# A change to a kernel

A Trainium2 kernel in raw Bass. Each change is traced through the code before it is run; then its result is given, and at the end why.

## The inputs

From the reference program:

~~~python
D_MODEL = 2048
BATCH = 1
SEQ = 256
DEPTH = 1
N_MIXERS = 4
HEAD_DIM = 128
N_HEADS = D_MODEL // HEAD_DIM
Q_BLOCK = 128
EPS = 1e-6
FOX_FGATE_BIAS = 2.0
MLA_Q_RANK = 512
MLA_KV_RANK = 512
MLA_NOPE = 128
MLA_ROPE = 64
MLA_V = 128
ROPE_THETA = 10000.0
SGU_CHUNK = 128
SGU_WIDTH = D_MODEL
SGU_GROUP_DIM = 128
SGU_GROUPS = SGU_WIDTH // SGU_GROUP_DIM
D_FF = 5632
CONV_WIDTH = 3
CHUNK = 64
HG_HEADS = 8
HG_DK = 128
HG_DV = 128
HG_WIDTH = HG_HEADS * HG_DV
AT_HEADS = 16
AT_DH = 64
AT_WIDTH = AT_HEADS * AT_DH
LEFT_CHUNKS = 8
BAND = (LEFT_CHUNKS + 1) * CHUNK
REL_CLIP = 256
N_REL = 2 * REL_CLIP + 1
D_FF_2 = 4 * D_MODEL
N_BRANCH = 2
D_IN = 4 * HG_WIDTH + 3 * AT_WIDTH + N_BRANCH * D_MODEL
SPLIT_POINTS = (HG_WIDTH, 2 * HG_WIDTH, 3 * HG_WIDTH, 4 * HG_WIDTH,
                4 * HG_WIDTH + AT_WIDTH, 4 * HG_WIDTH + 2 * AT_WIDTH, 4 * HG_WIDTH + 3 * AT_WIDTH)
_drawn_inputs = setup_inputs
def setup_inputs(seed=0):
    out = dict(first_inputs(seed))
    for name, value in second_inputs(seed + 1).items():
        if name != "x":
            out[name + "_2"] = value
    return out
def setup_inputs(seed=0):
    import zlib
    import numpy as np
    out = dict(_drawn_inputs(seed))
    spreads = {}
    factors = {'ffn_conv_b': 7.111,
     'hg_norm_w_2': 25.502,
     'rel_bias_2': 24.554,
     'norm_mix_w_2': 6.469,
     'norm_mlp_w_2': 16.437,
     'norm_final_w_2': 7.393}
    for name, (base, spread) in spreads.items():
        noise = np.random.default_rng([zlib.crc32(name.encode()), seed]).standard_normal(out[name].shape)
        drawn = base * np.exp(spread * noise) if base else spread * noise
        out[name] = __import__('jax').numpy.asarray(drawn.astype(out[name].dtype))
    for name, factor in factors.items():
        out[name] = (out[name] * factor).astype(out[name].dtype)
    return out
~~~

## The kernel

This version passes the check below. Parts that the changes do not touch are left out, as marked.

~~~python
from contextlib import ExitStack
import numpy as np
import concourse.bass as bass
from concourse import mybir
ALU = mybir.AluOpType
ACT = mybir.ActivationFunctionType
AX_X, AX_XY = mybir.AxisListType.X, mybir.AxisListType.XY
F32 = mybir.dt.float32
F32R = mybir.dt.float32r
U8 = mybir.dt.uint8
P = 128
T = 256
TT = T // P
# ... lines 14 to 17 left out
CW = 512
JT = CW // P
RING = 4
AHEAD = RING - 1
SLOT_K = 2
SPC = KT // SLOT_K
NCH = D // CW
FOX_H = 16
GROUPS = FOX_H // JT
# ... lines 27 to 33 left out
REL = 256
# ... lines 35 to 37 left out
C_ID, C_CAUSAL, C_BAND, C_END = 0, 128, 384, 640
# ... lines 39 to 63 left out
        self.start, self.per = self.n, per
# ... lines 65 to 68 left out
def build_program(nc, a, out):
    with ExitStack() as ctx:
        def sb(name, shape, dt=F32):
            return ctx.enter_context(nc.sbuf_tensor(name, shape, dt))
        def sem(name):
            return ctx.enter_context(nc.semaphore(name))
        raw = sb("raw", [P, RING, SLOT_K * CW])
        w_hi = sb("w_hi", [P, RING, SLOT_K * CW], F32R)
        w_lo = sb("w_lo", [P, RING, SLOT_K * CW], F32R)
        A_hi, A_lo = sb("A_hi", [P, KT, T], F32R), sb("A_lo", [P, KT, T], F32R)
        B_hi, B_lo = sb("B_hi", [P, KT, T], F32R), sb("B_lo", [P, KT, T], F32R)
        C_hi, C_lo = sb("C_hi", [P, JT, T], F32R), sb("C_lo", [P, JT, T], F32R)
# ... lines 81 to 90 left out
        ident = const[:, C_ID:C_ID + P]
# ... lines 92 to 111 left out
        acc = ctx.enter_context(nc.psum_tensor("acc", [P, 8, CW], F32))
        BK = [(0, 1), (2, 3), (4, 5), (6, 7)]
        D1_BANKS, D1_TURN, D1_LAST = [BK[2], BK[3], BK[2], BK[3]], [BK[0], BK[3], BK[1], BK[0]], [BK[3], BK[0], BK[1], BK[3]]
        D2_BANKS, D2_LAST = [BK[1], BK[2], BK[3], BK[1]], [BK[0], BK[2], BK[3], BK[1]]
        turn_ps = acc[:, 4:6, :].rearrange("p b c -> p (b c)")
        pair3 = acc[:, 6:8, :].rearrange("p b c -> p (b c)")
        landed = [sem(f"landed{i}") for i in range(RING)]
        w_hi_ready, w_lo_ready, slot_done = sem("w_hi_ready"), sem("w_lo_ready"), sem("slot_done")
# ... lines 120 to 134 left out
        squares, sums, rstd_ready = sem("squares"), sem("sums"), sem("rstd_ready")
# ... lines 136 to 164 left out
        def rounds(slots):
            assert slots % RING == 0
            return slots // RING
# ... lines 168 to 170 left out
        B3 = rounds(2 * SPC + NCH * JT // SLOT_K)
# ... lines 172 to 176 left out
        B7 = rounds(SPC + NCH * JT // SLOT_K)
# ... lines 178 to 223 left out
        def fox_steps(p, last=False):
            begun = (3, 5, 7, 9)
            after = {"mix": 4, "turn_p": 2, "score": 0, "turn_qk": -1} if last else \
# ... lines 227 to 231 left out
        qT, kT = unit(4)[:, 0:T], unit(4)[:, T:2 * T]
        cum = unit(5)[0:FOX_H, 0:T]
        logf = unit(5)[:, 2 * T:2 * T + TT * FOX_H].rearrange("p (t c) -> p t c", t=TT)
        until = unit(5)[:, 3 * T:4 * T]
        fw_raw = unit(6)[:, 0:256]
        f_lin = unit(6)[0:2 * FOX_H, 320:320 + T]
# ... lines 238 to 253 left out
        biased = scratch[:, 4:6, :].rearrange("p u c -> p (u c)").rearrange("p (h t) -> p h t", t=T)
        rel_rows = scratch[:, 11:13, :].rearrange("p u c -> p (u c)").rearrange("p (h t) -> p h t", t=T)
        q2T, k2T = unit(6)[:, 0:T], unit(6)[:, T:2 * T]
# ... lines 257 to 282 left out
        def in_turn(w):
            return w.rearrange("p (h n) -> p n h", h=2)
        def columns(o):
            return o.rearrange("p (n h) -> p n h", h=2)
        def in_order(o):
            return o.rearrange("p (n h) -> p h n", h=2)
        def halved(v):
            return v.rearrange("p (h n) -> p h n", h=2)
        @block.sync
        def _(sp):
            x = a["x"].rearrange("b (t p) d -> p (b t) d", p=P)
            def load(R, p, w, row, col, wait=True):
                ring = p % RING
                if wait:
                    sp.wait_ge(w_lo_ready, RING * R + p - AHEAD)
                src = w[row:row + SLOT_K * P, bass.ds(col, CW)].rearrange("(k p) n -> p k n", p=P)
                sp.dma_start(raw[:, ring, :].rearrange("p (k n) -> p k n", k=SLOT_K), src).then_inc(landed[ring], 16)
            def fox_body(R, g, first=False):
                for k in range(3):
                    for s in range(SPC):
                        p = k * SPC + s
                        if first and p == 0:
                            first_loads()
                            continue
                        if first and p < NCH:
                            load(R, p, a["w1"], s * SLOT_K * P, g * CW + k * D, wait=False)
                            c = slice(p * CW, (p + 1) * CW)
                            sp.dma_start(resid[:, :, c], x[:, :, c]).then_inc(x_in[p], 16)
                            continue
                        load(R, p, a["w1"], s * SLOT_K * P, g * CW + k * D)
            def first_loads():
                h = CW // 2
                sp.dma_start(resid[:, :, 0:h], x[:, :, 0:h]).then_inc(x_early, 16)
                sp.dma_start(raw[:, 0, 0:CW], a["w1"][0:P, 0:CW]).then_inc(w_early, 16)
                sp.dma_start(raw[:, 0, CW:2 * CW], a["w1"][P:2 * P, 0:CW]).then_inc(landed[0], 16)
                sp.dma_start(resid[:, :, h:CW], x[:, :, h:CW]).then_inc(x_in[0], 16)
            fox_body(R1, 0, first=True)
            with sp.Fori(1, GROUPS) as g:
                fox_body(R1 + F1 * g, g)
            for p, (c, k) in enumerate(OUT1):
                load(R2, p, a["wo1"], k * SLOT_K * P, c * CW)
            def ups1(R, i):
                for k in range(2):
                    for s in range(SPC):
                        load(R, k * SPC + s, a["up1"], s * SLOT_K * P, i * CW + k * D_FF)
            def downs(R, p0, w, i):
                for n in range(NCH):
                    for s in range(JT // SLOT_K):
                        rows = w[bass.ds(i * CW + s * SLOT_K * P, SLOT_K * P), n * CW:(n + 1) * CW]
                        p = p0 + n * (JT // SLOT_K) + s
                        sp.wait_ge(w_lo_ready, RING * R + p - AHEAD)
                        sp.dma_start(raw[:, p % RING, :].rearrange("p (k n) -> p k n", k=SLOT_K),
                                     rows.rearrange("(k p) n -> p k n", p=P)).then_inc(landed[p % RING], 16)
            ups1(R3, 0)
            with sp.Fori(1, FFN1) as i:
                R = R3 + U1 + B3 * (i - 1)
                ups1(R, i)
                downs(R, 2 * SPC, a["down1"], i - 1)
            downs(R4 - 2, 0, a["down1"], FFN1 - 1)
            for c, col in enumerate(Z2_COL):
                for s in range(SPC):
                    load(R4, c * SPC + s, a["w2"], s * SLOT_K * P, col)
            for n in range(NCH):
                for s in range(SPC):
                    w, r = (a["wa"], s) if s < SPC // 2 else (a["wb"], s - SPC // 2)
                    load(R5, n * SPC + s, w, r * SLOT_K * P, n * CW)
            for n in range(NCH):
                for s in range(SPC):
                    load(R6, n * SPC + s, a["wo2"], s * SLOT_K * P, n * CW)
            def ups2(R, i):
                for s in range(SPC):
                    load(R, s, a["up2"], s * SLOT_K * P, i * CW)
            ups2(R7, 0)
            with sp.Fori(1, FFN2) as i:
                R = R7 + U2 + B7 * (i - 1)
                ups2(R, i)
                downs(R, SPC, a["down2"], i - 1)
            downs(R_END - 2, 0, a["down2"], FFN2 - 1)
            o = out.rearrange("b (t p) d -> p (b t) d", p=P)
            for t in range(TT):
                for n in range(2):
                    for c, scaled in ((n, scaled_act), (2 + n, scaled_dve)):
                        v = slice(c * CW, (c + 1) * CW)
                        sp.wait_ge(scaled, 2 * t + n + 1)
                        sp.dma_start(o[:, t, v], resid[:, t, v]).then_inc(out_sent, 16)
            sp.wait_ge(out_sent, TT * NCH * 16)
        @block.tensor
        def _(pe):
            def gemm(R, p, hi, lo, kp, banks, first, last, late=None, half=None):
                pe.wait_ge(w_lo_ready, RING * R + p + 1)
                ring = p % RING
                for t in range(TT):
                    if late and t == 1:
                        pe.wait_ge(*late)
                    for kk in range(SLOT_K):
                        kt = kp * SLOT_K + kk
                        wh, wl = (in_turn(w[:, ring, kk * CW:(kk + 1) * CW]) for w in (w_hi, w_lo))
                        o, ts = columns(acc[:, banks[t], :]), slice(t * P, (t + 1) * P)
                        pe.matmul(o, hi[:, kt, ts], wh, start=first and kk == 0, stop=False)
                        pe.matmul(o, hi[:, kt, ts], wl, start=False, stop=False)
                        m = pe.matmul(o, lo[:, kt, ts], wh, start=False, stop=last and kk == SLOT_K - 1)
                    if half and t == 0:
                        m.then_inc(half, 1)
                m.then_inc(slot_done, 1)
            def turn(src, n):
                pe.wait_ge(turn_act, n)
                pe.wait_ge(turn_dve, n)
                for j in range(JT):
                    for t in range(TT):
                        m = pe.transpose(turn_ps[:, j * T + t * P:j * T + (t + 1) * P], src(t, j), ident)
                m.then_inc(turned, 1)
            def halves(u):
                return lambda t, j: u[:, t * CW + j * P:t * CW + (j + 1) * P]
            def chunk_of_resid(c):
                return lambda t, j: resid[:, t, c * CW + j * P:c * CW + (j + 1) * P]
            def turn_pair(j0, done):
                for j in (j0, j0 + 1):
                    for t in range(TT):
                        m = pe.transpose(acc[:, 4 + j, t * P:(t + 1) * P], chunk_of_resid(0)(t, j), ident)
                m.then_inc(done, 1)
            def turn_tabs():
                pe.wait_ge(tab_in, 16)
                for k, (rows, col) in enumerate([(G_END, 0)] + [(88, P * (1 + k)) for k in range(4)]):
                    m = pe.transpose(acc[:, 6 + k // 4, (col % CW):(col % CW) + rows], tabs[0:rows, k, :],
                                     ident[0:rows, 0:rows])
                m.then_inc(tabs_turned, 1)
            def gemm_first():
                for kk in range(SLOT_K):
                    pe.wait_ge(early_hi, kk + 1)
                    pe.wait_ge((w0_hi, w_hi_ready)[kk], 1)
                    wh, wl = (in_turn(w[:, 0, kk * CW:(kk + 1) * CW]) for w in (w_hi, w_lo))
                    o = [columns(acc[:, b, :]) for b in BK[0]]
                    for t in range(TT):
                        pe.matmul(o[t], A_hi[:, kk, t * P:(t + 1) * P], wh, start=kk == 0, stop=False)
                    pe.wait_ge((w0_lo, w_lo_ready)[kk], 1)
                    for t in range(TT):
                        pe.matmul(o[t], A_hi[:, kk, t * P:(t + 1) * P], wl, start=False, stop=False)
                    pe.wait_ge(early_lo, kk + 1)
                    for t in range(TT):
                        m = pe.matmul(o[t], A_lo[:, kk, t * P:(t + 1) * P], wh, start=False, stop=False)
                    if kk == 0:
                        pe.wait_ge(x_in[0], 16)
                        turn_pair(2, turned)
                m.then_inc(slot_done, 1)
            pe.wait_ge(ident_in, 16)
            pe.wait_ge(mix_in, 16)
            pe.transpose(acc[:, 3, 0:KT], mix_rows, ident[0:KT, 0:KT]).then_inc(mix_turned, 1)
            def first_steps(p):
                if p == 0:
                    pe.wait_ge(x_early, 16)
                    turn_pair(0, early_turned)
                if p == 1:
                    pe.wait_ge(turn_dve, TN_X + 1)
                if p in (1, 2, 3):
                    pe.wait_ge(x_in[p], 16)
                    turn(chunk_of_resid(p), TN_X + p)
                if p in (2, 4):
                    pe.wait_ge(turn_dve, TN_X + 1 + p // 2)
                if p == 4:
                    turn_tabs()
                if p == 6:
                    pe.wait_ge(turn_dve, NCH)
                if p == 9:
                    pe.wait_ge(f_lo, 1)
                    pe.wait_ge(tabs_kept, 1)
                    o = acc[0:2 * FOX_H, 6, 0:T]
                    for kt in range(KT):
                        pe.matmul(o, fw[:, kt, :], A_hi[:, kt, :], start=kt == 0, stop=False)
                        m = pe.matmul(o, fw[:, kt, :], A_lo[:, kt, :], start=False, stop=kt == KT - 1)
                    m.then_inc(f_turned, 1)
                if p == 11:
                    pe.wait_ge(f_kept, 1)
                    for t in range(TT):
                        m = pe.transpose(acc[:, 6, T + 2 * t * FOX_H:T + 2 * (t + 1) * FOX_H],
                                         f_lin[:, t * P:(t + 1) * P], ident[0:2 * FOX_H, 0:2 * FOX_H])
                    m.then_inc(f_turned, 1)
                if p == 2 * SPC:
                    cumulate()
            def cumulate():
                pe.wait_ge(log_f, 1)
                pe.wait_ge(late_in, 16)
                pe.matmul(acc[0:FOX_H, 7, 0:T], logf[:, 0, :], until, start=True, stop=False)
                pe.matmul(acc[0:FOX_H, 7, P:T], logf[:, 1, :], until[:, 0:P], start=False, stop=True).then_inc(cum_turned, 1)
            def scores(n, q, k):
                pe.wait_ge(masked, n)
                for t in range(TT):
                    o = acc[:, 6, t * P:t * P + (t + 1) * P]
                    m = pe.matmul(o, q[:, t * P:(t + 1) * P], k[:, 0:(t + 1) * P], start=True, stop=True)
                m.then_inc(scored, 1)
            def pair_scores(n):
                pe.wait_ge(masked, n)
                for t, u in ((0, 0), (1, 1), (1, 0), (0, 1)):
                    r = slice(u * AT_D, (u + 1) * AT_D)
                    o = acc[:, (6, 4)[u], t * P:t * P + (t + 1) * P]
# ... lines 477 to 480 left out
            def turn_probs(n, buf):
                pe.wait_ge(probs, n + 1)
                pe.wait_ge(probs_kept, n)
                for c in range(3):
                    m = pe.transpose(acc[:, 7, c * P:(c + 1) * P], prob[:, buf, c * P:(c + 1) * P], ident)
                m.then_inc(probs_turned, 1)
            def fox_step(kind, g, j):
# ... lines 488 to 493 left out
                if kind == "mix":
# ... lines 495 to 498 left out
                    pe.matmul(acc[:, 5, 0:T], v(0, j), pT[:, 0, 0:T], start=True, stop=False)
                    pe.matmul(acc[:, 5, P:T], v(1, j), pT[:, 0, T:T + P], start=False, stop=True).then_inc(mixed, 1)
            def fox_pass(R, g, first=False):
                for p in range(3 * SPC):
# ... lines 503 to 507 left out
                    c, s = divmod(p, SPC)
                    late = None
                    if s == 0 and c == 0 and not first:
                        pe.wait_ge(z1_first, 3 * g)
                        late = z1_out, 3 * g
# ... lines 513 to 517 left out
                    gemm(R, p, A_hi, A_lo, s, BK[c % 2], s == 0, s == SPC - 1, late, z1_half if s == SPC - 1 else None)
# ... lines 519 to 522 left out
            for p, (c, k) in enumerate(OUT1):
                for kind, j in fox_steps(p, last=True):
                    fox_step(kind, GROUPS - 1, j)
                late = None
                if k == 0:
                    if c == 0:
                        pe.wait_ge(z1_first, 3 * GROUPS)
                        late = z1_out, 3 * GROUPS
# ... lines 531 to 536 left out
                gemm(R2, p, B_hi, B_lo, k, BK[c % 2], k == 0, k == SPC - 1, late)
            def ups1(R, i, first=False):
                for p in range(2 * SPC):
                    c, s = divmod(p, SPC)
# ... lines 541 to 551 left out
            def downs(R, p0, banks, free, ready, steps=None, operand=(C_hi, C_lo)):
                for q in range(2 * NCH):
                    n, s = divmod(q, 2)
# ... lines 555 to 560 left out
                    gemm(R, p0 + q, *operand, s, banks[n], s == 0, s == 1)
            ups1(R3, 0, first=True)
            def pass1(R, i, banks=D1_BANKS, steps=None):
# ... lines 564 to 566 left out
                downs(R, 2 * SPC, banks, [None, None, third, fourth], (gated, i), steps)
# ... lines 568 to 583 left out
            def level(g, k):
                n = (LEVELS + 1) * g + k
                o = turn_ps if k % 2 == 0 else pair3
# ... lines 587 to 593 left out
                if k == LEVELS:
                    z = Z[k % 2]
                    for j in range(JT):
                        m = pe.matmul(o[:, j * P:(j + 1) * P], z[:, j * T:j * T + P], z[:, j * T + P:(j + 1) * T],
                                      start=True, stop=True)
                else:
# ... lines 600 to 603 left out
                    for b in range(2 * JT):
                        if h < P // 4:
                            for r in range(0, P, 32):
                                c, x = slice(b * P + r, b * P + r + 32), o[r:r + 32, b * P + r:b * P + r + 32]
# ... lines 608 to 610 left out
                        for r in range(0, P, 2 * h):
                            early = slice(b * P + r, b * P + r + h)
                            later = slice(b * P + r + h, b * P + r + 2 * h)
# ... lines 614 to 627 left out
            def at_step(kind, g, j):
# ... lines 629 to 636 left out
                if kind == "mix" and j % 2 == 1:
# ... lines 638 to 640 left out
                    heads = [(slice(u * AT_D, (u + 1) * AT_D), (j - 1 + u) * AT_D) for u in range(2)]
                    for u, (r, d) in enumerate(heads):
                        pe.matmul(acc[r, 5, 0:T], v2[:, d:d + AT_D], pT[:, u, 0:T], start=True, stop=False)
                    for u, (r, d) in enumerate(heads):
                        m = pe.matmul(acc[r, 5, P:T], v2[:, CW + d:CW + d + AT_D], pT[:, u, T:T + P],
                                      start=False, stop=True)
                    m.then_inc(mixed, 2)
            for p in range(Z2 * SPC):
                c, s = divmod(p, SPC)
# ... lines 650 to 669 left out
            for p in range(NCH * SPC):
                n, s = divmod(p, SPC)
# ... lines 672 to 680 left out
            for p in range(NCH * SPC):
                n, s = divmod(p, SPC)
# ... lines 683 to 707 left out
            def downs2(R, p0, i, operand, banks=D2_BANKS):
                downs(R, p0, banks, [None, None, None, (down2_out, 4 * i - 3)], (up2_lo, i), None, operand)
# ... lines 710 to 717 left out
            def last_downs():
# ... lines 719 to 723 left out
                for t in range(TT):
                    for q in range(H, 2 * NCH):
                        if t == 0:
                            pe.wait_ge(w_lo_ready, RING * (R_END - 2) + q + 1)
                        o, ts = columns(acc[:, D2_LAST[q // 2][t], :]), slice(t * P, (t + 1) * P)
                        for kk in range(SLOT_K):
                            wh, wl = (in_turn(w[:, q % RING, kk * CW:(kk + 1) * CW]) for w in (w_hi, w_lo))
                            kt, last = q % 2 * SLOT_K + kk, q % 2 == 1 and kk == SLOT_K - 1
                            pe.matmul(o, A_hi[:, kt, ts], wh, start=q % 2 == 0 and kk == 0, stop=False)
                            pe.matmul(o, A_hi[:, kt, ts], wl, start=False, stop=False)
                            m = pe.matmul(o, A_lo[:, kt, ts], wh, start=False, stop=last)
# ... lines 735 to 738 left out
        def _(act):
            chain = Chain(act, act_self)
            def split(R, p):
                q = p + AHEAD
                act.wait_ge(landed[q % RING], 16 * (R + q // RING + 1))
                if not (isinstance(R, int) and R + q // RING == 0):
                    act.wait_ge(slot_done, RING * R + p)
                act.activation(w_hi[:, q % RING, :], raw[:, q % RING, :], ACT.Copy).then_inc(w_hi_ready, 1)
            def evacuate(dst, banks, scale, after, done, func=ACT.Copy, half=None, first=None, blocks=False):
                for t in range(TT):
                    if half and t == 0:
                        act.wait_ge(*half)
                    elif not half and t == 0 or half and t == 1:
                        act.wait_ge(slot_done, after)
                    if blocks:
                        m = evacuate_blocks(dst, t, banks[t], scale)
                    else:
                        m = act.activation(halved(dst[:, t * CW:(t + 1) * CW]), in_order(acc[:, banks[t], :]), func,
# ... lines 757 to 760 left out
            def evacuate_blocks(dst, t, bank, scale, func=ACT.Copy):
                for h in range(2):
                    src = in_order(acc[:, bank, :])[:, h, :].rearrange("p (j b q) -> p j b q", j=JT // 2, b=4)
                    m = act.activation(by_block(dst, t)[:, h * JT // 2:(h + 1) * JT // 2], src, func, scale=scale[:, t:t + 1])
# ... lines 765 to 773 left out
            def operand(n, hi, kt, g=None):
                act.wait_ge(turned, on_pe(n + 1))
                if g is None:
                    m = act.activation(hi[:, kt:kt + JT, :].rearrange("p k t -> p (k t)"), turn_ps, ACT.Copy)
                else:
                    for j in range(JT):
                        m = act.activation(hi[:, kt + j, :], turn_ps[:, j * T:(j + 1) * T], ACT.Copy,
                                           scale=gain[:, g + kt + j:g + kt + j + 1])
                m.then_inc(turn_act, 1)
            def operand_back(n, src, hi, kt, g=None):
                nth = BY_BLOCK.index(n)
                act.wait_ge(half_back, 64 * (nth + 1))
                if g is not None:
                    for j in range(JT):
                        v = src.rearrange("p (a j e) -> p j a e", a=4, j=JT)[:, j]
                        m = act.activation(v, v, ACT.Copy, scale=gain[:, g + kt + j:g + kt + j + 1])
                    chain.link(m)
                act.activation(in_tokens(hi[:, kt:kt + JT, :]), from_quads(src), ACT.Copy).then_inc(turn_act, 1)
# ... lines 792 to 798 left out
            def keep_probs(n, u=0):
                act.wait_ge(probs_turned, n + 1)
                act.wait_ge(mixed, n - u)
                act.activation(pT[:, u, :], acc[:, 7, 0:3 * P], ACT.Copy).then_inc(probs_kept, 1)
            def keep_mix(n, nth, dst):
                act.wait_ge(mixed, n + 1)
                act.activation(dst, acc[:, 5, 0:T].unsqueeze(1), ACT.Copy).then_inc(mixed_hi, 1)
            act.dma_start(ident, a["const"][:, C_ID:C_ID + P]).then_inc(ident_in, 16)
            act.dma_start(mix_rows, a["rows"][0:KT, :]).then_inc(mix_in, 16)
            act.wait_ge(mix_turned, 1)
            chain.link(act.activation(gain[:, G_MIX:G_MIX + KT], acc[:, 3, 0:KT], ACT.Copy))
            def early_operand(j):
                return act.activation(A_hi[:, j, :], acc[:, 4 + j, 0:T], ACT.Copy,
                                      scale=gain[:, G_MIX + j:G_MIX + j + 1])
            def early_split(kk):
                v = slice(kk * CW, (kk + 1) * CW)
                return act.activation(w_hi[:, 0, v], raw[:, 0, v], ACT.Copy)
# ... lines 816 to 821 left out
            early_split(1).then_inc(w_hi_ready, 1)
# ... lines 823 to 829 left out
            def keep_tabs():
                act.wait_ge(tabs_turned, 1)
                act.activation(gain[:, KT:G_END], acc[:, 6, KT:G_END], ACT.Copy)
                act.activation(conv[:, 0:3, :], acc[:, 6, P:4 * P].rearrange("p (k c) -> p k c", k=3)[:, :, 0:88], ACT.Copy)
                chain.link(act.activation(conv[:, 3, :], acc[:, 7, 0:88], ACT.Copy))
                act.activation(fq_scale, gain[:, G_FQ:G_FQ + 1], ACT.Copy, scale=-float(P) ** -0.5).then_inc(tabs_kept, 1)
            def first_steps(p):
# ... lines 837 to 855 left out
                if p == 9:
                    act.wait_ge(f_turned, 1)
                    act.activation(f_lin, acc[0:2 * FOX_H, 6, 0:T], ACT.Copy).then_inc(f_kept, 1)
# ... lines 859 to 878 left out
            def spread_gates(g):
                h = slice(g * JT, (g + 1) * JT)
# ... lines 881 to 896 left out
            def fox_pass(R, g, first=False):
                for p in range(3 * SPC):
# ... lines 899 to 906 left out
                    c, s = divmod(p, SPC)
                    if s == SPC - 1:
                        if not first:
                            act.wait_ge(*((mixed, JT * g) if c == 2 else (qk_block, 2 * g - 1 + c)))
                        evacuate((stage_q, stage_k, v_sb)[c], BK[c % 2], rstd, RING * R + p + 1, z1_out,
                                 half=(z1_half, 3 * g + c + 1), first=z1_first,
# ... lines 913 to 917 left out
            for p in range(NCH * SPC):
                split(R2, p)
                for kind, j in fox_steps(p, last=True):
# ... lines 921 to 933 left out
            def conv_tap(i, half, src, dst, done):
                for j in range(JT):
                    col = JT * i + j + half * (D_FF // P)
                    m = act.activation(dst[:, j * T:(j + 1) * T], src[:, j * T:(j + 1) * T], ACT.Identity,
# ... lines 938 to 951 left out
            def value_step(k, i, R):
# ... lines 953 to 959 left out
                if k == 5:
                    act.wait_ge(slot_done, RING * R)
                    gated_value(i)
            def gated_value(i, hi=C_hi):
                act.wait_ge(product, i + 1)
                act.activation(hi[:, 0:JT, :].rearrange("p k t -> p (k t)"), u_T, ACT.Copy).then_inc(gated_hi, 1)
            def last_gated(half):
                act.wait_ge(product, FFN1 + half)
                act.activation(B_hi[:, 2 * half:2 * half + 2, :].rearrange("p k t -> p (k t)"),
                               u_T[:, half * CW:(half + 1) * CW], ACT.Copy).then_inc(gated_hi, 1)
            def ups1(R, i, first=False, at=0, last=False):
                for p in range(2 * SPC):
# ... lines 972 to 982 left out
                    if last and p >= 2 * SPC - 2:
                        gate_step(p - 2 * SPC + 2, i)
                    if p % SPC == SPC - 1:
# ... lines 986 to 988 left out
                        if last and c:
                            evacuate(up_q, BK[c], rstd, RING * R + p + 1, up1_out)
                            continue
                        act.wait_ge(slot_done, RING * R + p + 1)
# ... lines 993 to 1006 left out
            ups1(R4 - 2 - B3, FFN1 - 1, last=True)
            for q in range(2 * NCH):
                split(R4 - 4, q)
                gate_step(q + 3, FFN1 - 1)
                if q == 2:
                    act.wait_ge(gated, FFN1 - 1)
                    act.wait_ge(turned, on_pe(TN_VALUE + 1))
                    conv_tap(FFN1 - 1, 1, turn_ps, u_T, turn_act)
# ... lines 1015 to 1022 left out
            def keep_z2(c):
                after = RING * R4 + SPC * (c + 1)
                banks = BK[c % 2]
                if c < 8:
                    g, k = divmod(c, 4)
# ... lines 1028 to 1033 left out
                    evacuate((stage_q, stage_k, h_v, h_g)[k], banks, rstd, after, z2_out)
# ... lines 1035 to 1038 left out
                elif 8 <= c < 11 or 14 <= c < 17:
                    g, k = divmod(c - 8, 6)
                    if k == 1 or k == 0 and g:
                        act.wait_ge(qk_sent, 16 * (2 * GROUPS + 2 * g + k))
                    if k < 2:
                        act.wait_ge(*((qk_block, 2 * GROUPS + 1 + k) if g else (half_block, BY_BLOCK.index(tn_hg(1, 1)) + 1)))
                        evacuate((stage_q, stage_k)[k], banks, rstd, after, z2_out, blocks=True)
                    else:
                        act.wait_ge(*((mixed, FOX_H + 8) if g else (turn_dve, tn_hg(1, 1) + 1)))
                        evacuate(v2, banks, rstd, after, z2_out)
                else:
# ... lines 1050 to 1059 left out
                    evacuate(unit(GATE_U[c - 11 if c < 14 else c - 14]), banks, rstd, after, z2_out)
# ... lines 1061 to 1104 left out
            for p in range(NCH * SPC):
                split(R5, p)
                n, s = divmod(p, SPC)
# ... lines 1108 to 1115 left out
            for p in range(NCH * SPC):
                split(R6, p)
                n, s = divmod(p, SPC)
# ... lines 1119 to 1127 left out
            def up2_operand(i, hi):
                act.wait_ge(up2_back, 64 * (i + 1))
                act.activation(in_tokens(hi[:, 0:JT, :]), from_quads(block_t), ACT.Copy).then_inc(up2_hi, 1)
            def ups2(R, i, first=False, at=2):
                for p in range(SPC):
# ... lines 1133 to 1139 left out
                    if not first and p == at:
                        act.wait_ge(slot_done, RING * R)
# ... lines 1142 to 1144 left out
                act.wait_ge(slot_done, RING * R + SPC)
# ... lines 1146 to 1200 left out
        def _(dve):
            chain = Chain(dve, dve_self)
            f32 = lambda ap: ap.bitcast(F32)
            def split(R, p):
                q = p + AHEAD
                dve.wait_ge(w_hi_ready, RING * R + q + 1)
                dve.tensor_tensor(w_lo[:, q % RING, :], raw[:, q % RING, :], f32(w_hi[:, q % RING, :]),
                                  ALU.subtract).then_inc(w_lo_ready, 1)
            def operand(n, hi, lo, kt, g=None):
                dve.wait_ge(turn_act, n + 1)
                if g is None:
                    m = dve.tensor_tensor(flat(lo[:, kt:kt + JT, :]), turn_ps, f32(flat(hi[:, kt:kt + JT, :])), ALU.subtract)
                else:
                    for j in range(JT):
                        m = dve.scalar_tensor_tensor(
                            out=lo[:, kt + j, :], in0=turn_ps[:, j * T:(j + 1) * T],
                            scalar=gain[:, g + kt + j:g + kt + j + 1], in1=f32(hi[:, kt + j, :]),
                            op0=ALU.mult, op1=ALU.subtract)
                m.then_inc(turn_dve, 1)
            def operand_back(n, src, hi, lo, kt):
                dve.wait_ge(turn_act, n + 1)
                dve.tensor_tensor(in_tokens(lo[:, kt:kt + JT, :]), from_quads(src), f32(in_tokens(hi[:, kt:kt + JT, :])),
                                  ALU.subtract).then_inc(turn_dve, 1)
            def half_blocks(n, x, src, ready):
# ... lines 1225 to 1228 left out
                for t in range(TT):
                    m = dve.transpose(block_columns(x, t), src(t).rearrange("p (j b q) -> p b j q", j=JT, b=4))
# ... lines 1231 to 1238 left out
            def add_chunk(c, banks, after, done):
                dve.wait_ge(slot_done, after)
                v = resid[:, :, c * CW:(c + 1) * CW].rearrange("p t (h n) -> p t h n", h=2)
                dve.tensor_tensor(v, v, acc[:, banks[0]:banks[1] + 1, :].rearrange("p t (n h) -> p t h n", h=2),
# ... lines 1243 to 1245 left out
            def mask_scores(n, buf, added, bank=6):
                dve.wait_ge(scored, n + 1)
                dve.memset(wait_slot, 0.0)
                for t in range(TT):
                    v = slice(t * P, t * P + (t + 1) * P)
                    m = dve.tensor_tensor_reduce(
                        out=prob[:, buf, v], in0=acc[:, bank, v], in1=added(t),
# ... lines 1253 to 1261 left out
            def keep_mix(nth, hi, lo):
                dve.wait_ge(mixed_hi, nth + 1)
                dve.tensor_tensor(lo, acc[:, 5, 0:T].unsqueeze(1), f32(hi), ALU.subtract).then_inc(mixed_lo, 1)
            def early_operand(j):
                dve.wait_ge(*((early_hi, j + 1) if j < 3 else (turn_act, 1)))
                return dve.scalar_tensor_tensor(
                    out=A_lo[:, j, :], in0=acc[:, 4 + j, 0:T], scalar=gain[:, G_MIX + j:G_MIX + j + 1],
                    in1=f32(A_hi[:, j, :]), op0=ALU.mult, op1=ALU.subtract)
            def early_split(kk):
                v = slice(kk * CW, (kk + 1) * CW)
                dve.wait_ge((w0_hi, w_hi_ready)[kk], 1)
                return dve.tensor_tensor(w_lo[:, 0, v], raw[:, 0, v], f32(w_hi[:, 0, v]), ALU.subtract)
# ... lines 1274 to 1276 left out
            early_split(1).then_inc(w_lo_ready, 1)
# ... lines 1278 to 1282 left out
            def first_steps(p):
# ... lines 1284 to 1303 left out
                if p == 11:
# ... lines 1305 to 1307 left out
                    for half in range(2):
                        for t in range(TT):
                            v = f_logit[:, t * FOX_H:(t + 1) * FOX_H]
                            col = T + (2 * t + half) * FOX_H
                            m = dve.scalar_tensor_tensor(out=v, in0=acc[:, 6, col:col + FOX_H], scalar=rstd[:, t:t + 1],
                                                         in1=v if half else f_bias, op0=ALU.mult, op1=ALU.add)
                        if half == 0:
# ... lines 1315 to 1321 left out
                if p == 2 * SPC:
                    dve.wait_ge(const_in, 16)
                    dve.wait_ge(cum_turned, 1)
                    dve.tensor_copy(cum, acc[0:FOX_H, 7, 0:T]).then_inc(cum_kept, 1)
# ... lines 1326 to 1383 left out
            for p in range(NCH * SPC):
                split(R2, p)
                for kind, j in fox_steps(p, last=True):
# ... lines 1387 to 1392 left out
                for m in range(NCH):
                    if p == OUT1_END[m] - 1:
                        add_chunk(m, BK[m % 2], RING * R2 + p + 1, res1_out)
# ... lines 1396 to 1400 left out
            def conv_taps(i, half, d, src, dst, js=range(JT)):
                for j in js:
                    col = JT * i + j + half * (D_FF // P)
                    v = dst[:, j * T + d:(j + 1) * T]
                    m = dve.scalar_tensor_tensor(out=v, in0=src[:, j * T:(j + 1) * T - d],
# ... lines 1406 to 1428 left out
            def gated_low(i, hi, lo):
                dve.wait_ge(gated_hi, i + 1)
                dve.tensor_tensor(flat(lo[:, 0:JT, :]), u_T, f32(flat(hi[:, 0:JT, :])), ALU.subtract).then_inc(gated, 1)
            def ups1(R, i, first=False, at=0, last=False):
                for p in range(2 * SPC):
                    split(R, p)
                    if last and p == 2 * SPC - 1:
# ... lines 1436 to 1449 left out
            def downs(R, p0, banks, done, ahead=True, steps=None, turn=None, early=None):
                for q in range(2 * NCH):
# ... lines 1452 to 1455 left out
                    if turn is not None and q == 0:
# ... lines 1457 to 1459 left out
                    if q % 2 == 1:
                        add_chunk(q // 2, banks[q // 2], RING * R + p0 + q + 1, done)
# ... lines 1462 to 1476 left out
            def half_taps(half):
                js = range(2 * half, 2 * half + 2)
                chain.link(conv_taps(FFN1 - 1, 1, 1, turn_ps, u_T, js))
                m = conv_taps(FFN1 - 1, 1, 2, turn_ps, u_T, js)
                if half == 0:
# ... lines 1482 to 1484 left out
            def half_product(half):
                if half:
                    dve.wait_ge(turn_dve, TN_VALUE + 1)
                v = slice(half * CW, (half + 1) * CW)
                dve.tensor_tensor(u_T[:, v], u_T[:, v], g_T[:, v], ALU.mult).then_inc(product, 1)
            def half_low(half):
                dve.wait_ge(gated_hi, FFN1 + half)
                k = slice(2 * half, 2 * half + 2)
                dve.tensor_tensor(flat(B_lo[:, k, :]), u_T[:, half * CW:(half + 1) * CW], f32(flat(B_hi[:, k, :])),
# ... lines 1494 to 1502 left out
            ups1(R4 - 2 - B3, FFN1 - 1, last=True)
# ... lines 1504 to 1511 left out
            def make_level(g, k):
                h = 1 << (k - 1)
                z = blocks_of(Z[k % 2], h)
                q, kk, r, e = (blocks_of(u, h) for u in (h_q, h_k, run, rest))
                if k > 1:
                    dve.wait_ge(lv_done, (LEVELS + 1) * g + k - 1)
                dve.tensor_tensor(z[:, :, 0, :], kk[:, :, 0, :], e[:, :, 0, :], ALU.mult)
# ... lines 1519 to 1525 left out
            def keep_level(g, k):
# ... lines 1527 to 1532 left out
                o = turn_ps if k % 2 == 0 else pair3
# ... lines 1534 to 1538 left out
            for p in range(Z2 * SPC):
# ... lines 1540 to 1547 left out
                if step:
# ... lines 1549 to 1555 left out
                    if kind == "turn_f":
                        dve.memset(rest, 1.0).then_inc(lv_ready, 1)
                        dve.wait_ge(turn_act, tn_hg(g, 1) + 1)
                        for j in range(JT):
                            h = g * JT + j
                            v = slice(j * T, (j + 1) * T)
# ... lines 1562 to 1597 left out
                for g, at in enumerate((AT_AT[0] - 1, AT_AT[0] + 24)):
                    if p == at:
                        dve.wait_ge(bias_in[g], 16)
                        mask = const[:, C_BAND:C_BAND + T].unsqueeze(1).to_broadcast([P, 8, T])
# ... lines 1602 to 1617 left out
            for p in range(NCH * SPC):
                split(R5, p)
                n, s = divmod(p, SPC)
# ... lines 1621 to 1624 left out
                if s % H == H - 1:
                    k = s // H
                    dve.wait_ge(gate2_sig, n + 1)
                    dve.wait_ge(slot_done, RING * R5 + p + 1)
# ... lines 1629 to 1631 left out
                    dve.tensor_tensor((stage_q, stage_k)[k].rearrange("p (t h n) -> p t h n", t=TT, h=2), g3,
                                      acc[:, 2 * k:2 * k + 2, :].rearrange("p t (n h) -> p t h n", h=2),
# ... lines 1634 to 1637 left out
            for p in range(NCH * SPC):
                split(R6, p)
                n, s = divmod(p, SPC)
# ... lines 1641 to 1648 left out
                if s == SPC - 1:
                    add_chunk(n, BK[n % 2], RING * R6 + p + 1, res2_out)
            def up2_operand(i, hi, lo):
                dve.wait_ge(up2_hi, i + 1)
                dve.tensor_tensor(in_tokens(lo[:, 0:JT, :]), from_quads(block_t), f32(in_tokens(hi[:, 0:JT, :])),
# ... lines 1654 to 1679 left out
            def gain_chunk(c):
                dve.wait_ge(squares, NCH * 4 + c + 1)
                v = slice(c * CW, (c + 1) * CW)
                dve.tensor_tensor(resid[:, :, v], resid[:, :, v], gain_out[:, v].unsqueeze(1).to_broadcast([P, TT, CW]),
                                  ALU.mult).then_inc(gained, 1)
            def add_tile(t, c):
                dve.wait_ge(tile_done, 2 * t + c - 1)
                v = halved(resid[:, t, c * CW:(c + 1) * CW])
                dve.tensor_tensor(v, v, in_order(acc[:, D2_LAST[c][t], :]), ALU.add).then_inc(last_added, 1)
            def gain_tile(t):
                dve.wait_ge(last_squared, 2 * t + 1)
                v = slice(2 * CW, 3 * CW)
# ... lines 1692 to 1711 left out
            for q in range(NCH):
                split(R_END - 2, q)
                if q % 2 == 1:
                    add_chunk(q // 2, D2_LAST[q // 2], RING * (R_END - 2) + q + 1, down2_out)
# ... lines 1716 to 1729 left out
        def _(pool):
# ... lines 1731 to 1806 left out
            def load_bias(g):
                rel = a["rel"]
                src = bass.AP(tensor=rel.tensor, offset=rel[8 * g:8 * g + 1, REL - P + 1:REL - P + 2].offset,
                              ap=[[1, P], [2 * REL + 1, 8], [1, T]])
                pool.dma_start(rel_rows, src).then_inc(bias_in[g], 16)
# ... lines 1812 to 1856 left out
def kernel(**inputs):
# ... lines 1858 to 1882 left out
    out = nc.dram_tensor("out_h", (1, T, D), F32, kind="ExternalOutput").ap()
# ... lines 1884 to 1886 left out
~~~

## The check

Each version is built for the chip and then run in the instruction-level simulator with its race detector on. The run must end, and the outputs must be finite and agree with the reference within bounds. A version can fail by a data race, a semaphore race, a deadlock, NaN or inf, wrong values, a read of memory that it has not written, or a refusal by the build. The simulator fills memory that was never written with NaN and refuses most reads of bytes that still belong to an earlier tile.

## Change 1, to the kernel above

~~~diff
--- before.py
+++ after.py
@@ -387,9 +387,13 @@
             def turn(src, n):
                 pe.wait_ge(turn_act, n)
                 pe.wait_ge(turn_dve, n)
-                for j in range(JT):
-                    for t in range(TT):
-                        m = pe.transpose(turn_ps[:, j * T + t * P:j * T + (t + 1) * P], src(t, j), ident)
+                for swap in range(2):
+                    for i in range(2 * TT):
+                        j, t = divmod(i, TT)
+                        for h in ((0, 1), (1, 0))[swap]:
+                            k = j + 2 * (h ^ swap)
+                            r, c = slice(h * P // 2, (h + 1) * P // 2), k * T + t * P + h * P // 2
+                            m = pe.transpose(turn_ps[:, c:c + P // 2], src(t, k)[r, :], ident[r, r])
                 m.then_inc(turned, 1)
             def halves(u):
                 return lambda t, j: u[:, t * CW + j * P:t * CW + (j + 1) * P]
~~~

### Trace

1. The diff has one hunk, in `turn` on the tensor engine. Eight 128-row transposes become sixteen 64-row ones, `turn_ps[:, c:c + P // 2]` from `src(t, k)[r, :]` with `ident[r, r]`. The waits on `turn_act` and `turn_dve` stay, as does the single `m.then_inc(turned, 1)`. The PSUM involved is `acc[:, 4:6, :]`, banks 4 and 5.

2. Is every block still written once? With JT = 4 and TT = 2, `i` runs 0..3, giving (j, t) = (0,0), (0,1), (1,0), (1,1). For swap 0, h = 0 gives k = j and h = 1 gives k = j + 2. For swap 1, h = 1 gives k = j and h = 0 gives k = j + 2. All four k, both t and both h occur once.

3. Are the values right? `h * P // 2` is 0 or 64. The first trip has r = 0:64 and c = 0, so columns 0..63 receive the first 64 tokens. A middle trip, swap 0, i = 2, h = 1, has k = 3, t = 0, c = 768 + 64 = 832, the second half of block (3, 0). The last, swap 1, i = 3, h = 0, has k = 3, t = 1, c = 768 + 128 = 896, so it ends at column 960, while 960..1023 came from swap 0. The diagonal square `ident[64:128, 64:128]` is itself an identity. The numbers agree with the old result.

4. Are the operands legal? Input and identity start on the same partition, 0 or 64, both allowed row positions. The output starts at partition 0 and has 128 partitions and 64 fp32 columns. `turn_tabs` already transposes fewer than 128 rows with a cut `ident`. No output crosses the bank edge at column 512.

5. Could clearing written-bits lose data? Transposes accumulate nothing here, and the Trainium skill's PSUM page says a first matmul clears bits and not data. Columns written earlier in the bank stand.

6. Does the lone increment cover all sixteen? The Trainium skill's TensorE page states that matmuls end in program order and that one increment on the last tile's matmul is sound. Readers waiting on `turned` therefore see finished data.

7. Which row tile writes which bank? Blocks k = 0, 1 lie in bank 4, and k = 2, 3 in bank 5. In swap 0, rows 0:64 write bank 4 and rows 64:128 write bank 5. In swap 1, rows 64:128 write bank 4 and rows 0:64 write bank 5. Within one swap the two row tiles keep separate banks; across the two swaps both tiles write both banks, on all four quadrants.

8. Is the crossing ordered? Around the boundary the queue holds (h0, bank 4), (h1, bank 5), (h1, bank 4), (h0, bank 5). No wait, semaphore or full-row matmul stands between the swaps. The reversed order `((0, 1), (1, 0))[swap]` keeps opposite-tile writes to one bank from being adjacent: one instruction lies between them. Adjacent h1 transposes share rows, and matmuls start and end in order, which argues that (h0, bank 4) is finished before (h1, bank 4) writes.

9. That argument rests on timing and not on synchronization. The Trainium skill's PSUM page says different row tiles cannot access one bank at the same time, that the hardware does not arbitrate, and that software must synchronize them; two such writes of one tiling mode in one bank and quadrant raise a collision. Between (h0, bank 4) and (h1, bank 4) nothing shares rows with both, since the transpose between them uses only rows 64:128. The same holds for bank 5, with only h1 work between the pair.

10. How do nearby passing lines treat row tiles? `pair_scores` uses `(6, 4)[u]`, so each row tile owns a bank. No printed line lets two row tiles share a bank and quadrant without a wait.

11. Are neighbours outside `turn` disturbed? The earlier turns' readers of banks 4 and 5 are held by the same two waits, and a later `turn` waits on both consumers again. The crossing inside the function remains the only new exposure.

12. Values, shapes, coverage and completion hold. The one exposed place is the unsynchronized swap of banks between row tiles, softened by in-order start and end. The forecast is a reported PSUM conflict between those writes, held with limited confidence; should the in-order completion be accepted as ordering, the version would pass.

Verdict before the run: it fails with a data race (chance of passing: 45 in 100).

### Result

The version failed with a data race.

~~~text
PsumBankConflict: PSUM bank conflict (core 0): PE WRITE(acc) and the earlier PE WRITE(acc) both use PSUM bank 4, partitions 0-31, and nothing orders them: the earlier instruction is PE instruction #28 and engine PE is only synchronized with PE instructions through #15. PSUM collision: two Tensor Engine matmuls from different row tiles (stationary operands at SBUF partitions 0 and 64, tiling mode 64x128) write the same PSUM bank quadrant (partitions 0-127 and 0-127) without ordering. The PE array runs different row tiles of one tiling mode concurrently; on trn2 this is NRT error 1004 (PSUM_COLLISION) at 4 or more fp32 columns per matmul and silently wrong sums at 1-2 columns.
Prior Instruction I-1343 :  PE Matmult out=[dt.float32@acc_set+2432:[[4096, 128], [1, 64]]] in=[dt.float32@const_set:[[640, 64], [1, 64]], dt.float32@resid_set+2688:[[4096, 64], [1, 128]]] start_tensor_calc=True stop_tensor_calc=True is_transpose=True tile_size=(64, 128) tile_position=(0, 0) 
Current Instruction I-1345 :  PE Matmult out=[dt.float32@acc_set+2112:[[4096, 128], [1, 64]]] in=[dt.float32@const_set+41024:[[640, 64], [1, 64]], dt.float32@resid_set+262656:[[4096, 64], [1, 128]]] start_tensor_calc=True stop_tensor_calc=True is_transpose=True tile_size=(64, 128) tile_position=(64, 0) 
~~~

## Trying a fix

Steps 7 to 9 found it. PE #28 (I-1343, row tile 0, swap 0) and I-1345 (row tile 64, first of swap 1) both write bank 4; PE was synchronized only through #15. A completion wait between the swaps must supply the order, since queue order does not.

~~~diff
--- before.py
+++ after.py
@@ -134,4 +134,5 @@
         turned, turn_act, turn_dve = sem("turned"), sem("turn_act"), sem("turn_dve")
         squares, sums, rstd_ready = sem("squares"), sem("sums"), sem("rstd_ready")
+        turn_crossed = sem("turn_crossed")
         z1_out, res1_out, up1_out, down1_out = sem("z1_out"), sem("res1_out"), sem("up1_out"), sem("down1_out")
         up1_block, up1_sent, up1_back, up1_flat = sem("up1_block"), sem("up1_sent"), sem("up1_back"), sem("up1_flat")
@@ -388,5 +389,10 @@
                 pe.wait_ge(turn_act, n)
                 pe.wait_ge(turn_dve, n)
+                at = n if isinstance(n, int) else TN_VALUE
+                crossing = n - sum(b < at for b in BY_BLOCK)
                 for swap in range(2):
+                    if swap:
+                        m.then_inc(turn_crossed, 1)
+                        pe.wait_ge(turn_crossed, crossing)
                     for i in range(2 * TT):
                         j, t = divmod(i, TT)
~~~

The eighth transpose raises turn_crossed, and the wait before swap 1 orders both banks. Index 0 is done by turn_pair, so turn n should be the nth crossing, less the earlier BY_BLOCK entries. The main risk is that count: left-out calls, and a loop index taken to follow the same entries as TN_VALUE, could make it too high, a deadlock, or too low, the race again. One more semaphore is a smaller risk. Passing is more likely than not. Chance of passing: 66 in 100.

The patched version passed the check.

The run confirms that the completion wait orders both bank crossings, and that the count built from `BY_BLOCK` and `TN_VALUE`, partly a guess at left-out lines, neither deadlocks nor leaves a reported race; the patched version was not run on a chip. The patch cures the fault and keeps all sixteen 64-row transposes. It gives up the overlap between the swaps and spends one semaphore. No printed line outside `turn` shows the same slip.

## Why change 1 failed

The deciding rule is in the message and in the Trainium skill's PSUM page: two row tiles of one tiling mode may not write one bank × quadrant unordered, and disjoint columns do not help. Before the change every transpose in `turn` used all 128 rows, so it had only one row tile.

A chip is exposed to the same fault: for such colliding writes the same page measured error 1004 at 4 or more fp32 columns, and these writes have 64.

The trace in hindsight. Steps 7 to 9 decided it and hold.

Step 8 also reports an argument that in-order start and end "argues that (h0, bank 4) is finished before (h1, bank 4) writes". The Trainium skill's TensorE page starts row tiles about 4 ns apart and runs them concurrently, so ends in issue order do not keep their writes to one bank apart. Step 9 withdrew this as timing, yet step 12 kept the conflict "softened by in-order start and end"; the check gives no credit for that.

The result settles the doubt in step 12: without a wait, the checker does not accept in-order start and end as ordering between row tiles. The patch's wait counts the completion of the eighth transpose, which ends after the seven issued before it. The patched version, which adds a real completion wait at the crossing and leaves the transposes as they were, passed, and no second fault showed.

To carry over. When a full-row transpose or matmul is cut into row tiles, list the PSUM bank and quadrants each row tile writes over the whole sequence. A bank × quadrant passed from one row tile to another of the same tiling mode needs real ordering, such as a wait on the earlier write's completion; an intervening instruction that uses the rows of only one of the two tiles, or disjoint columns, do not supply it.
